# A change to a kernel

A Trainium2 kernel in Tile for eight cores. Each change is traced through the code before it is run; then its result is given, and at the end why.

## The inputs

From the reference program:

~~~python
D_MODEL = 1024
BATCH = 1
SEQ = 512
DEPTH = 1
ATTN_HEADS = 8
ATTN_KV_HEADS = 2
ATTN_GROUP = ATTN_HEADS // ATTN_KV_HEADS
HEAD_DIM = 64
WINDOW = 128
BLOCK = 128
NUM_BUCKETS = 32
MAX_DISTANCE = 128
GLA_HEADS = 4
GLA_KEY_DIM = D_MODEL // 2
GLA_VAL_DIM = D_MODEL
GLA_HEAD_K = GLA_KEY_DIM // GLA_HEADS
GLA_HEAD_V = GLA_VAL_DIM // GLA_HEADS
GLA_GATE_RANK = 16
GLA_GATE_TAU = 16.0
GLA_CHUNK = 64
D_FF = -(-8 * D_MODEL // (3 * 256)) * 256
PLE_DIM = 256
EPS = 1e-6
SPLITS = (ATTN_HEADS * HEAD_DIM, ATTN_KV_HEADS * HEAD_DIM, ATTN_KV_HEADS * HEAD_DIM,
          GLA_KEY_DIM, GLA_KEY_DIM, GLA_VAL_DIM, GLA_GATE_RANK, GLA_VAL_DIM,
          D_MODEL, D_MODEL)
D_IN = (ATTN_HEADS * HEAD_DIM + 2 * ATTN_KV_HEADS * HEAD_DIM + 2 * GLA_KEY_DIM
        + 2 * GLA_VAL_DIM + GLA_GATE_RANK + 2 * D_MODEL)
kernel_name = "hybrid_swa_gla_gated_merge"
_first_inputs = setup_float32
_narrow_inputs = setup_float32
~~~

The reference program's inputs, by name, type and shape, before any split over the cores:

~~~text
x: bfloat16 [1, 512, 1024]
p: bfloat16 [1, 1, 512, 256]
w_in: bfloat16 [1, 1024, 5904]
w_gk2: bfloat16 [1, 16, 512]
b_gk: bfloat16 [1, 512]
sinks: bfloat16 [1, 8]
rel_table: bfloat16 [32, 8]
w_proj_attn: bfloat16 [1, 512, 1024]
w_proj_gla: bfloat16 [1, 1024, 1024]
gla_norm: bfloat16 [1, 256]
w_out: bfloat16 [1, 1024, 1024]
norm_mix: bfloat16 [1, 1024]
norm_ffn: bfloat16 [1, 1024]
w_ffn_in: bfloat16 [1, 1024, 5632]
w_ffn_out: bfloat16 [1, 2816, 1024]
norm_ple: bfloat16 [1, 1024]
w_ple_gate: bfloat16 [1, 1024, 1024]
w_ple: bfloat16 [1, 256, 1024]
norm_final: bfloat16 [1024]
~~~

## The kernel

This version passes the check below.

~~~python
import contextlib
import math
import numpy as np
import ml_dtypes
import concourse.bass as bass
from concourse import mybir
from concourse.libnrt import ArmIdentity, logical_to_physical_core_id
from concourse.kernels.custom_comms.operand import get_peer_info
BF = mybir.dt.bfloat16
F32 = mybir.dt.float32
U16 = mybir.dt.uint16
ACT = mybir.ActivationFunctionType
ALU = mybir.AluOpType
POOL = mybir.EngineType.Pool
GROUPS = [list(range(8))]
ALL = ("core_a", "core_b", "hbm")
TG = ("core_a", "core_b")
LN_EXP = "natural_log_exp_and_others"
EXP_TANH = "exp_and_others"
SILU_TANH = "silu_and_others"
D = 1024
S = 512
EPS = 1e-6
ZMIN = -160.0
FF = 1408
EXT = 384
WINDOW = 4
def input_shard_spec():
    return {
        "p": (None, None, TG, None),
        "w_gk2": (None, None, TG),
        "b_gk": (None, TG),
        "sinks": (None, ALL),
        "rel_table": (None, ALL),
        "w_proj_attn": (None, None, "hbm"),
        "w_proj_gla": (None, None, "hbm"),
        "w_out": (None, "hbm", None),
        "w_ffn_out": (None, "hbm", None),
        "w_ple_gate": (None, None, "hbm"),
        "w_ple": (None, None, "hbm"),
        "norm_final": ("hbm",),
    }
def _bucket(dist):
    if dist < 16:
        return dist
    large = 16 + int(np.float32(np.log(np.float32(dist / 16.0))) / np.float32(math.log(8.0)) * np.float32(16))
    return min(large, 31)
def _onehot():
    t = np.zeros((33, EXT), dtype=np.float32)
    for m in range(EXT):
        dist = 255 - m
        if 0 <= dist < 128:
            t[_bucket(dist), m] = -1.0
        else:
            t[32, m] = 1e30
    return t.astype(ml_dtypes.bfloat16)
def kernel(tc, ins, outs):
    nc = tc.nc
    V, A, PE, G, SP = nc.vector, nc.scalar, nc.tensor, nc.gpsimd, nc.sync
    out = outs[0]
    c_onehot = nc.inline_tensor(_onehot(), name="c_onehot")
    with contextlib.ExitStack() as stk:
        sb = stk.enter_context(tc.sbuf_pool(name="sb", bufs=1))
        rot = stk.enter_context(tc.sbuf_pool(name="rot", bufs=2))
        dr = stk.enter_context(tc.tile_pool(name="dr", bufs=1, space=bass.MemoryType.DRAM))
        pp = stk.enter_context(tc.psum_pool(name="pp", bufs=1))
        stk.enter_context(tc.manual_schedule())
        def T(shape, dt, name):
            return sb.tile(shape, dt, name=name)
        BANKS = {"mm": 4, "acc": 2, "tr": 2}
        def bank(tag="mm", dt=F32, name=None):
            return pp.tile([128, 512 if dt == F32 else 1024], dt, tag=tag, bufs=BANKS[tag], name=name or tag)
        early_cm = tc.sbuf_pool(name="early", bufs=1)
        early = early_cm.__enter__()
        def E(shape, dt, name):
            return early.tile(shape, dt, name=name)
        loads = []
        def wload(dst, src):
            d = SP.dma_start(out=dst, in_=src)
            if len(loads) >= WINDOW:
                tc.add_manual_dep(
                    d.ins, loads[-WINDOW].ins.name,
                    mybir.DependencyInfo(mybir.DependencyClass.Sync, mybir.DependencyReason.DATA), reason="load window",
                )
            loads.append(d)
        def rsqrt(dst, src, scale=1.0):
            A.activation(dst, src, ACT.Ln, bias=epst[:], scale=scale)
            A.activation(dst, dst, ACT.Exp, scale=-0.5)
        x_sb = E([128, 4, D], BF, "x_sb")
        xr = ins["x"][0].rearrange("(t p) d -> p t d", p=128)
        vecA = E([9, 128], BF, "vecA")
        tab = E([32, 1], BF, "tab")
        onehot = E([33, EXT], BF, "onehot")
        w_gk = E([128, 8, 16], BF, "w_gk")
        w_gk2 = E([16, 128], BF, "w_gk2")
        win = ins["w_in"][0].rearrange("(k p) n -> p k n", p=128)
        A.dma_start(out=vecA[0:8, :], in_=ins["norm_mix"][0].rearrange("(k p) -> k p", p=128))
        for t in range(4):
            SP.dma_start(out=x_sb[:, t, :], in_=xr[:, t, :])
        A.preload_act_table_set(LN_EXP)
        zero = T([128, 512], BF, "zero")
        V.memset(zero[:], 0.0)
        epst = T([128, 1], F32, "epst")
        V.memset(epst[:], EPS)
        lnhalf = T([128, 1], F32, "lnhalf")
        V.memset(lnhalf[:], math.log(0.5))
        ident = T([128, 128], BF, "ident")
        G.memset(ident[:], 0.0)
        G.affine_select(out=ident[:], in_=ident[:], compare_op=ALU.not_equal, fill=1.0, base=0, pattern=[[-1, 128]], channel_multiplier=1)
        tabx = E([33, 128], BF, "tabx")
        G.dma_start(out=tab[:], in_=ins["rel_table"][:, :])
        G.dma_start(out=onehot[:], in_=c_onehot[:])
        G.dma_start(out=w_gk2[:], in_=ins["w_gk2"][0])
        G.dma_start(out=vecA[8:9, :], in_=ins["b_gk"][:, :])
        G.memset(tabx[32:33, :], 1.0)
        mask = E([128, 512], BF, "mask")
        dT = E([128, 512], BF, "dT")
        G.memset(dT[:], 0.0)
        G.memset(mask[:], 1.0)
        G.affine_select(out=mask[:], in_=mask[:], compare_op=ALU.is_ge, fill=0.0, base=0, pattern=[[0, 4], [1, 128]], channel_multiplier=-1)
        G.tensor_copy(tabx[0:32, :], tab[:].to_broadcast([32, 128]))
        def warmup(n):
            ps = bank("mm", name="warm")
            for _ in range(n):
                PE.matmul(ps[:], lhsT=zero[:, 0:128], rhs=zero[:], start=True, stop=True)
        SP.dma_start(out=w_gk[:], in_=win[:, :, 2816:2832])
        pid = SP.partition_id()
        hh = SP.snap(pid // 2)
        par = SP.snap(pid % 2)
        kvh = SP.snap(pid // 4)
        def wcols(dst, start, n):
            wload(dst, win[:, :, bass.ds(start, n)])
        w_qk = E([128, 8, 128], BF, "w_qk")
        w_kg = E([128, 8, 128], BF, "w_kg")
        w_qg = E([128, 8, 128], BF, "w_qg")
        w_tm = E([128, 8, 320], BF, "w_tm")
        wcols(w_kg[:], 1280 + hh * 128, 128)
        wcols(w_qg[:], 768 + hh * 128, 128)
        wcols(w_qk[:, :, 0:64], pid * 64, 64)
        wcols(w_qk[:, :, 64:128], 512 + kvh * 64, 64)
        wcols(w_tm[:, :, 0:128], 1792 + pid * 128, 128)
        wcols(w_tm[:, :, 128:192], 640 + kvh * 64, 64)
        wcols(w_tm[:, :, 192:320], 2832 + pid * 128, 128)
        sink_b = E([128, 1], BF, "sink_b")
        SP.dma_start(out=sink_b[:], in_=ins["sinks"][0].partition_broadcast(128))
        vecB = E([18, 128], BF, "vecB")
        SP.dma_start(out=vecB[0:8, :], in_=ins["norm_ffn"][0].rearrange("(k p) -> k p", p=128))
        SP.dma_start(out=vecB[8:16, :], in_=ins["norm_ple"][0].rearrange("(k p) -> k p", p=128))
        SP.dma_start(out=vecB[16:18, :], in_=ins["gla_norm"][0].rearrange("(k p) -> k p", p=128))
        w_ga = T([128, 8, 512], BF, "w_ga")
        w_gg = T([128, 8, 512], BF, "w_gg")
        w_pa = T([128, 4, 512], BF, "w_pa")
        w_pg = T([128, 8, 512], BF, "w_pg")
        p_sb = E([128, 256], BF, "p_sb")
        w_pl = E([128, 2, 512], BF, "w_pl")
        w_o = T([128, 4, D], BF, "w_o")
        w1 = T([128, 8, 2 * FF], BF, "w1")
        nf = T([128, 512], BF, "nf")
        for h in range(4):
            wload(w_ga[:, 2 * h : 2 * h + 2, :], win[:, 2 * h : 2 * h + 2, bass.ds(3856 + par * 512, 512)])
        for h in range(4):
            wload(w_gg[:, 2 * h : 2 * h + 2, :], win[:, 2 * h : 2 * h + 2, bass.ds(4880 + par * 512, 512)])
        wpa_r = ins["w_proj_attn"][0].rearrange("(r p) n -> p r n", p=128)
        for h in range(2):
            wload(w_pa[:, 2 * h : 2 * h + 2, :], wpa_r[:, 2 * h : 2 * h + 2, :])
        wload(p_sb[:], ins["p"][0, 0])
        wload(w_pl[:], ins["w_ple"][0].rearrange("(k p) n -> p k n", p=128))
        wpg_r = ins["w_proj_gla"][0].rearrange("(r p) n -> p r n", p=128)
        for h in range(4):
            wload(w_pg[:, 2 * h : 2 * h + 2, :], wpg_r[:, 2 * h : 2 * h + 2, :])
        wo_r = ins["w_out"][0].rearrange("(k p) n -> p k n", p=128)
        for h in range(4):
            wload(w_o[:, h : h + 1, :], wo_r[:, h : h + 1, :])
        w1r = ins["w_ffn_in"][0].rearrange("(k p) n -> p k n", p=128)
        CH = [(0, 512), (512, 512), (1024, 384)]
        for off, n in CH:
            for base in (0, FF):
                for h in range(4):
                    ks = slice(2 * h, 2 * h + 2)
                    wload(w1[:, ks, base + off : base + off + n], w1r[:, ks, bass.ds(par * FF + 2 * base + off, n)])
        send_a = T([128, 8, 64], BF, "send_a")
        recv_a = T([128, 8, 64], BF, "recv_a")
        send_g = T([128, 8, 65], F32, "send_g")
        recv_g = T([128, 8, 65], F32, "recv_g")
        warmup(4)
        psx = [[bank("tr", BF), bank("tr", BF)], [bank("acc", BF), bank("acc", BF)]]
        def xT(t):
            for k in range(8):
                o = (k % 4) * 256 + (t % 2) * 128
                PE.transpose(psx[t // 2][k // 4][:, o : o + 128], x_sb[:, t, k * 128 : k * 128 + 128], ident[:])
        hT = E([128, 8, S], BF, "hT")
        vecTA = E([128, 8], F32, "vecTA")
        bgk = E([128, 1], F32, "bgk")
        def xev(tp, then=None):
            for k in range(4):
                if k == 1 and then:
                    then()
                for eng, kk in ((V, k), (A, k + 4)):
                    src = psx[tp][kk // 4][:, k * 256 : k * 256 + 256]
                    dst = hT[:, kk, tp * 256 : tp * 256 + 256]
                    if eng is V:
                        V.tensor_scalar(dst, src, vecTA[:, kk : kk + 1], None, ALU.mult)
                    else:
                        A.activation(dst, src, ACT.Copy, scale=vecTA[:, kk : kk + 1])
        ssq = E([128, 4], F32, "ssq")
        rsx = E([128, 4], F32, "rsx")
        rsh = E([128, 4], F32, "rsh")
        hilo = E([128, 4, 2], BF, "hilo")
        def ssq_act(t):
            junk = rot.tile([128, D], BF, tag="junk", bufs=1, name="junk")
            A.activation(junk[:], x_sb[:, t, :], ACT.Square, scale=1.0 / 32.0, accum_out=ssq[:, t : t + 1])
        def ssq_dve(t):
            junk = rot.tile([128, D], BF, tag="junkv", bufs=1, name="junkv")
            V.tensor_tensor_reduce(
                out=junk[:], in0=x_sb[:, t, :], in1=x_sb[:, t, :], scale=1.0 / D, scalar=0.0,
                op0=ALU.mult, op1=ALU.add, accum_out=ssq[:, t : t + 1],
            )
        psv = bank("mm", BF)
        PE.transpose(psv[:, 0:8], vecA[0:8, :], ident[0:8, 0:8])
        V.tensor_copy(vecTA[:], psv[:, 0:8])
        xT(0)
        ssq_act(0)
        xT(1)
        ssq_dve(1)
        ssq_act(2)
        xev(0)
        xT(2)
        xT(3)
        pse = bank("mm")
        PE.matmul(pse[:, 0:EXT], lhsT=tabx[:], rhs=onehot[:], start=True, stop=True)
        ssq_dve(3)
        A.activation(rsx[:], ssq[:], ACT.Ln, bias=epst[:])
        xev(1, lambda: A.activation(rsx[:], rsx[:], ACT.Exp, scale=-0.5))
        psk = bank("mm")
        pskg = bank("mm")
        def half(tp, w, ps):
            for k in range(8):
                c = slice(tp * 256, tp * 256 + 256)
                PE.matmul(ps[:, c], lhsT=w[:, k, :], rhs=hT[:, k, c], start=k == 0, stop=k == 7)
        half(0, w_gk, psk[0:16, :])
        half(0, w_kg, pskg)
        V.tensor_copy(hilo[:, :, 0], rsx[:])
        V.tensor_tensor(hilo[:, :, 1], rsx[:], hilo[:, :, 0], ALU.subtract)
        V.tensor_scalar(rsh[:], rsx[:], 0.5, None, ALU.mult)
        half(1, w_gk, psk[0:16, :])
        gkT = E([16, S], BF, "gkT")
        V.tensor_copy(gkT[:], psk[0:16, :])
        psr = bank("mm")
        for t in range(4):
            for i in range(2):
                PE.matmul(psr[:, t * 128 : t * 128 + 128], lhsT=hilo[:, t, i : i + 1].to_broadcast([128, 128]), rhs=ident[:], start=i == 0, stop=i == 1)
        def projT(w, ks, ps):
            for k in ks:
                PE.matmul(ps[:], lhsT=w[:, k, :], rhs=hT[:, k, :], start=k == 0, stop=k == 7)
        psz = bank("mm")
        PE.matmul(psz[:], lhsT=w_gk2[:], rhs=gkT[:], start=True, stop=True)
        psb = bank("tr", BF)
        PE.transpose(psb[:, 0:9], vecA[:], ident[0:9, 0:9])
        half(1, w_kg, pskg)
        rsB = E([128, S], F32, "rsB")
        A.activation(rsB[:], psr[:], ACT.Copy)
        gpid = G.partition_id()
        ghh = G.snap(gpid // 2)
        hT_own = E([128, 8, 128], BF, "hT_own")
        G.tensor_copy(hT_own[:], hT[:, :, bass.ds(ghh * 128, 128)])
        rso_h = T([128, 1], F32, "rso_h")
        G.tensor_copy(rso_h[:], rsh[:, bass.ds(ghh, 1)])
        sink = E([128, 1], F32, "sink")
        nsink = E([128, 1], F32, "nsink")
        G.tensor_copy(sink[:], sink_b[:])
        G.tensor_scalar(nsink[:], sink[:], -1.0, None, ALU.mult)
        V.tensor_copy(bgk[:], psb[:, 8:9])
        zc = rot.tile([128, S], F32, tag="dd", bufs=7, name="zc")
        V.tensor_tensor(zc[:], psz[:], rsB[:], ALU.mult)
        az = E([128, S], F32, "az")
        A.activation(az[:], zc[:], ACT.Abs, bias=bgk[:])
        A.activation(az[:], az[:], ACT.Exp, scale=-1.0)
        A.activation(az[:], az[:], ACT.Ln, bias=1.0)
        A.preload_act_table_set(EXP_TANH)
        zd = E([128, S], F32, "zd")
        kgT = E([128, S], BF, "kgT")
        qgT = E([128, S], BF, "qgT")
        qaT = E([64, S], BF, "qaT")
        kaT = E([64, S], BF, "kaT")
        gc = E([128, S], F32, "gc")
        V.tensor_scalar(zd[:], zc[:], bgk[:], ZMIN, ALU.add, ALU.max)
        V.tensor_tensor(kgT[:], pskg[:], rsB[:], ALU.mult)
        ext = E([128, EXT], BF, "ext")
        V.tensor_copy(ext[:], pse[:, 0:EXT])
        V.tensor_scalar(zd[:], zd[:], 0.0, None, ALU.min)
        V.tensor_tensor_scan(gc[:], zd[:], az[:], 0.0, ALU.add, ALU.subtract)
        scr = dr.tile([128 * EXT], BF, name="scr")
        G.dma_start(out=scr[:].rearrange("(p n) -> p n", p=128), in_=ext[:])
        nbias = E([128, 256], BF, "nbias")
        sap = scr[:]
        G.dma_start(out=nbias[:], in_=bass.AP(tensor=sap.tensor, offset=sap.offset + 127, ap=[[EXT - 1, 128], [1, 256]]))
        psqg = bank("mm")
        projT(w_qg, range(8), psqg)
        psq = bank("mm")
        projT(w_qk, range(8), psq)
        def gdiff(h, eng):
            nb = S // (2 * h)
            gv = gc[:].rearrange("p (b two h) -> p b two h", two=2, h=h)
            dd = rot.tile([128, S], F32, tag="dd", bufs=7, name="dd")
            dv = dd[:].rearrange("p (b two h) -> p b two h", two=2, h=h)
            ref = gv[:, :, 0, h - 1 : h].to_broadcast([128, nb, h])
            eng.tensor_tensor(dv[:, :, 0, :], ref, gv[:, :, 0, :], ALU.subtract)
            eng.tensor_tensor(dv[:, :, 1, :], gv[:, :, 1, :], ref, ALU.subtract)
            return dd
        def gexp(dd, h, scale=1.0 / 16.0):
            ee = rot.tile([128, S], BF, tag="ee", bufs=3, name="ee")
            A.activation(ee[:], dd[:], ACT.Exp, scale=scale)
            return ee
        def gmul(ee, h):
            f = E([128, S], BF, f"f{h}")
            fv = f[:].rearrange("p (b two h) -> p b two h", two=2, h=h)
            ev = ee[:].rearrange("p (b two h) -> p b two h", two=2, h=h)
            kv = kgT[:].rearrange("p (b two h) -> p b two h", two=2, h=h)
            qv = qgT[:].rearrange("p (b two h) -> p b two h", two=2, h=h)
            V.tensor_tensor(fv[:, :, 0, :], ev[:, :, 0, :], kv[:, :, 0, :], ALU.mult)
            V.tensor_tensor(fv[:, :, 1, :], ev[:, :, 1, :], qv[:, :, 1, :], ALU.mult)
            return f
        gv16 = gc[:].rearrange("p (b h) -> p b h", h=16)
        dd0 = rot.tile([128, S], F32, tag="dd", bufs=7, name="dd0")
        V.tensor_tensor(dd0[:].rearrange("p (b h) -> p b h", h=16), gv16, gv16[:, :, 7:8].to_broadcast([128, 32, 16]), ALU.subtract)
        dd256 = gdiff(256, G)
        dd128 = gdiff(128, G)
        dd64 = gdiff(64, G)
        dd32 = gdiff(32, G)
        dd16 = gdiff(16, V)
        V.scalar_tensor_tensor(qgT[:], psqg[:], 128.0 ** -0.5, rsB[:], ALU.mult, ALU.mult)
        fq = E([128, S], BF, "fq")
        fk = E([128, S], BF, "fk")
        A.activation(fq[:], dd0[:], ACT.Exp, scale=1.0 / 16.0)
        A.activation(fk[:], dd0[:], ACT.Exp, scale=-1.0 / 16.0)
        ns = E([128, 4, 256], F32, "ns")
        nm = E([128, 4], F32, "nm")
        rsum = E([128, 4], F32, "rsum")
        es = E([128, 4], F32, "es")
        rden = E([128, 4], F32, "rden")
        pr = E([128, 4, 256], BF, "pr")
        prT = E([128, 8, 128], BF, "prT")
        va = E([128, 4, 192], BF, "va")
        so = E([128, 4, 128], F32, "so")
        def tm(t):
            ps = bank("acc" if t < 2 else "tr")
            for k in range(8):
                PE.matmul(ps[:, 0:192], lhsT=hT[:, k, t * 128 : t * 128 + 128], rhs=w_tm[:, k, 0:192], start=k == 0, stop=k == 7)
            A.activation(va[:, t, :], ps[:, 0:192], ACT.Copy, scale=rsx[:, t : t + 1])
        pss = [None] * 4
        def score(n):
            lo = 128 if n == 0 else 0
            pss[n] = pss[n - 2][:, 256:512] if n > 1 else bank("acc")
            PE.matmul(pss[n][:, lo:256], lhsT=qaT[:, n * 128 : n * 128 + 128], rhs=kaT[:, (n - 1) * 128 + lo : (n + 1) * 128], start=True, stop=True)
        def soft(n):
            lo = 128 if n == 0 else 0
            V.tensor_tensor_reduce(
                out=ns[:, n, lo:256], in0=pss[n][:, lo:256], in1=nbias[:, lo:256], scale=1.0, scalar=nsink[:],
                op0=ALU.add, op1=ALU.min, accum_out=nm[:, n : n + 1],
            )
            A.activation(pr[:, n, lo:256], ns[:, n, lo:256], ACT.Exp, bias=nm[:, n : n + 1], scale=-1.0, accum_out=rsum[:, n : n + 1])
        ee16 = gexp(dd16, 16)
        V.tensor_tensor(fk[:], fk[:], kgT[:], ALU.mult)
        V.tensor_tensor(fq[:], fq[:], qgT[:], ALU.mult)
        f16 = gmul(ee16, 16)
        ee256 = gexp(dd256, 256)
        f256 = gmul(ee256, 256)
        ee128 = gexp(dd128, 128)
        tm(0)
        f128 = gmul(ee128, 128)
        tm(1)
        V.scalar_tensor_tensor(qaT[:], psq[0:64, :], -0.125, rsB[0:64, :], ALU.mult, ALU.mult)
        V.tensor_tensor(kaT[:], psq[64:128, :], rsB[64:128, :], ALU.mult)
        ee64 = gexp(dd64, 64)
        f64 = gmul(ee64, 64)
        tm(2)
        ee32 = gexp(dd32, 32)
        f32_ = gmul(ee32, 32)
        tm(3)
        for n in range(4):
            score(n)
        soft(0)
        soft(1)
        sga = T([128, 512], BF, "sga")
        sgg = T([128, 512], BF, "sgg")
        def gate(w, s):
            ps = bank("mm")
            for k in range(8):
                PE.matmul(ps[:], lhsT=hT_own[:, k, :], rhs=w[:, k, :], start=k == 0, stop=k == 7)
            A.activation(s[:], ps[:], ACT.Tanh, scale=rso_h[:])
        col = stk.enter_context(contextlib.ExitStack())
        cc = col.enter_context(tc.collective(replica_groups=GROUPS, shared_outs=[recv_a[:], recv_g[:]], sems=2, stream="ea"))
        sem_a, sem_g = cc.sems
        aT = E([128, 4, 4, 128], BF, "aT")
        psd = bank("mm", name="psd")
        for j in range(4):
            b = 128 * j
            PE.matmul(psd[:, b : b + 128], lhsT=fk[:, b : b + 128], rhs=fq[:, b : b + 128], start=True, stop=True)
            for c in range(4):
                o = 32 * c
                PE.matmul(psd[o : o + 16, b + o + 16 : b + o + 32], lhsT=f16[:, b + o : b + o + 16], rhs=f16[:, b + o + 16 : b + o + 32], start=True, stop=True)
            for c in range(2):
                o = 64 * c
                PE.matmul(psd[o : o + 32, b + o + 32 : b + o + 64], lhsT=f32_[:, b + o : b + o + 32], rhs=f32_[:, b + o + 32 : b + o + 64], start=True, stop=True)
            PE.matmul(psd[0:64, b + 64 : b + 128], lhsT=f64[:, b : b + 64], rhs=f64[:, b + 64 : b + 128], start=True, stop=True)
        ps1 = bank("mm", name="ps1")
        for b in range(2):
            PE.matmul(ps1[:, b * 128 : b * 128 + 128], lhsT=f128[:, 256 * b : 256 * b + 128], rhs=f128[:, 256 * b + 128 : 256 * b + 256], start=True, stop=True)
        ps2 = bank("mm", name="ps2")
        for j in range(2):
            PE.matmul(ps2[:, j * 256 : j * 256 + 256], lhsT=f256[:, j * 128 : j * 128 + 128], rhs=f256[:, 256:512], start=True, stop=True)
        V.copy_predicated(dT[:], mask[:].bitcast(U16), psd[:])
        A.activation(aT[:].rearrange("p j i n -> p (j i) n")[:, 1:12:10, :], ps1[:, 0:256].rearrange("p (a n) -> p a n", a=2), ACT.Copy)
        A.activation(aT[:, 0:2, 2:4, :], ps2[:].rearrange("p (j i t) -> p j i t", j=2, i=2), ACT.Copy)
        soft(2)
        soft(3)
        def og(half):
            ps = bank("mm")
            for t in (2 * half, 2 * half + 1):
                o = (t % 2) * 128
                for k in range(8):
                    PE.matmul(ps[:, o : o + 128], lhsT=hT[:, k, t * 128 : t * 128 + 128], rhs=w_tm[:, k, 192:320], start=k == 0, stop=k == 7)
            e = rot.tile([128, 2, 128], F32, tag="oge", name="oge")
            for t in (2 * half, 2 * half + 1):
                A.activation(e[:, t % 2, :], ps[:, (t % 2) * 128 : (t % 2) * 128 + 128], ACT.Tanh, scale=rsh[:, t : t + 1])
            hs = slice(2 * half, 2 * half + 2)
            V.scalar_tensor_tensor(so[:, hs, :], e[:], 1.0, ps[:, 0:256].rearrange("p (i n) -> p i n", i=2), ALU.add, ALU.mult)
        sgd = send_g[:, :, 0:64].bitcast(BF).rearrange("p (t w) n -> p t w n", w=2)
        sgw = send_g[:].rearrange("p (t w) n -> p t w n", w=2)
        def glao(half):
            ps = bank("acc")
            for i in (2 * half, 2 * half + 1):
                c = slice((i % 2) * 128, (i % 2) * 128 + 128)
                for j in range(i + 1):
                    lhs = dT[:, i * 128 : i * 128 + 128] if j == i else aT[:, j, i, :]
                    PE.matmul(ps[:, c], lhsT=lhs, rhs=va[:, j, 0:128], start=j == 0, stop=j == i)
            hs = slice(2 * half, 2 * half + 2)
            for i in (2 * half, 2 * half + 1):
                c = slice((i % 2) * 128, (i % 2) * 128 + 128)
                V.scalar_tensor_tensor(sgd[:, i, 0, :], ps[:, c], rsx[:, i : i + 1], so[:, i, :], ALU.mult, ALU.mult)
            for i in (2 * half, 2 * half + 1):
                c = slice((i % 2) * 128, (i % 2) * 128 + 128)
                junk = rot.tile([128, 128], BF, tag="junk2", name="junk2")
                A.activation(junk[:], ps[:, c], ACT.Square, scale=1.0 / 16.0, accum_out=send_g[:, 2 * i, 64:65])
            (G if half == 0 else V).tensor_copy(sgw[:, hs, 1, :], sgw[:, hs, 0, :])
        og(0)
        V.tensor_scalar(es[:], nm[:], sink[:], None, ALU.add)
        A.activation(es[:], es[:], ACT.Exp)
        og(1)
        glao(0)
        glao(1)
        inc_g = cc.remote_dma_broadcast_einops(recv_g[:], send_g[:], remote_sem=sem_g, rearrange="R P S F -> S P R F")
        V.tensor_tensor(es[:], es[:], rsum[:], ALU.add)
        V.reciprocal(rden[:], es[:])
        pst = bank("tr", BF)
        for n in range(4):
            for j in range(2):
                if n == 0 and j == 0:
                    continue
                PE.transpose(pst[:, (2 * n + j) * 128 : (2 * n + j + 1) * 128], pr[:, n, j * 128 : j * 128 + 128], ident[:])
        V.tensor_copy(prT[:, 1:8, :], pst[:, 128:1024].rearrange("p (a b) -> p a b", b=128))
        psB = bank("acc", BF)
        PE.transpose(psB[:, 0:18], vecB[:], ident[0:18, 0:18])
        pso = bank("mm")
        for n in range(4):
            for i in range(1 if n == 0 else 0, 2):
                PE.matmul(pso[:, n * 64 : n * 64 + 64], lhsT=prT[:, 2 * n + i, :], rhs=va[:, n - 1 + i, 128:192], start=(i == 0 or n == 0), stop=i == 1)
        sav = send_a[:].rearrange("p (t w) n -> p t w n", w=2)
        for w in range(2):
            V.tensor_tensor(
                sav[:, :, w, :], pso[:, 0:256].rearrange("p (t n) -> p t n", t=4),
                rden[:].unsqueeze(2).to_broadcast([128, 4, 64]), ALU.mult,
            )
        inc_a = cc.remote_dma_broadcast_einops(recv_a[:], send_a[:], remote_sem=sem_a, rearrange="R P S F -> S P R F")
        vecTB = T([128, 18], F32, "vecTB")
        V.tensor_copy(vecTB[:, 0:16], psB[:, 0:16])
        V.tensor_scalar(vecTB[:, 16:18], psB[:, 16:18], 0.5, None, ALU.mult)
        gate(w_ga, sga)
        gate(w_gg, sgg)
        A.preload_act_table_set(LN_EXP)
        cc.wait_inc(sem_g, inc_g, acquire=[recv_g[:]])
        cc.wait_inc(sem_a, inc_a, acquire=[recv_a[:]])
        col.close()
        pw = T([128, 512], BF, "pw")
        pT = E([128, 256], BF, "pT")
        x_own = T([128, D], BF, "x_own")
        G.tensor_copy(x_own[:], x_sb[:, bass.ds(ghh, 1), :].rearrange("p t d -> p (t d)"))
        pst = bank("tr", BF)
        for k in range(2):
            PE.transpose(pst[:, k * 128 : k * 128 + 128], p_sb[:, k * 128 : k * 128 + 128], ident[:])
        V.tensor_copy(pT[:], pst[:, 0:256])
        ps = bank("acc")
        for k in range(2):
            PE.matmul(ps[:], lhsT=pT[:, k * 128 : k * 128 + 128], rhs=w_pl[:, k, :], start=k == 0, stop=k == 1)
        V.tensor_scalar(pw[:], ps[:], 0.5, None, ALU.mult)
        rg = T([128, 4], F32, "rg")
        rgv = recv_g[:].rearrange("p (h w) n -> p h w n", w=2)
        rgd = recv_g[:, :, 0:64].bitcast(BF)
        V.tensor_tensor(rg[:], rgv[:, :, 0, 64], rgv[:, :, 1, 64], ALU.add)
        rsqrt(rg[:], rg[:])
        early_cm.__exit__(None, None, None)
        late = stk.enter_context(tc.tile_pool(name="late", bufs=1, reuse_waits="tile"))
        def L(shape, dt, name):
            return late.tile(shape, dt, name=name)
        w2 = L([128, 11, D], BF, "w2")
        w2r = ins["w_ffn_out"][0].rearrange("(k p) n -> p k n", p=128)
        for f in range(11):
            wload(w2[:, f : f + 1, :], w2r[:, f : f + 1, :])
        w_pgt = L([128, 8, 512], BF, "w_pgt")
        wpgt_r = ins["w_ple_gate"][0].rearrange("(k p) n -> p k n", p=128)
        for h in range(4):
            wload(w_pgt[:, 2 * h : 2 * h + 2, :], wpgt_r[:, 2 * h : 2 * h + 2, :])
        wload(nf[:], ins["norm_final"][:].partition_broadcast(128))
        send_1 = L([128, D], BF, "send_1")
        recv_1 = L([128, D], BF, "recv_1")
        send_2 = L([128, D], BF, "send_2")
        recv_2 = L([128, D], BF, "recv_2")
        send_f = L([128, 257], F32, "send_f")
        recv_f = L([128, 8, 257], F32, "recv_f")
        G.memset(recv_f[:], 1.0)
        dg = L([128, 4, 128], BF, "dg")
        for h in range(4):
            if h < 2:
                V.tensor_scalar(dg[:, h, :], ident[:], rg[:, h : h + 1], None, ALU.mult)
            else:
                A.activation(dg[:, h, :], ident[:], ACT.Copy, scale=rg[:, h : h + 1])
        pot = [bank("mm", name="pot") for _ in range(2)]
        for h in range(4):
            for w in range(2):
                PE.matmul(pot[w][:, h * 128 : h * 128 + 128], lhsT=rgd[:, 2 * h + w, :], rhs=dg[:, h, :], start=True, stop=True)
        ogT = L([128, 2, 4, 128], BF, "ogT")
        A.activation(ogT[:, 0, :, :], pot[0][:].rearrange("p (h n) -> p h n", h=4), ACT.Copy, scale=vecTB[:, 16:17])
        V.tensor_scalar(ogT[:, 1, :, :], pot[1][:].rearrange("p (h n) -> p h n", h=4), vecTB[:, 17:18], None, ALU.mult)
        oaT = L([128, 512], BF, "oaT")
        pst = bank("tr", BF)
        rav = recv_a[:].rearrange("p r n -> p (r n)")
        for k in range(4):
            PE.transpose(pst[:, k * 128 : k * 128 + 128], rav[:, k * 128 : k * 128 + 128], ident[:])
        V.tensor_copy(oaT[:], pst[:, 0:512])
        ya = T([128, 512], F32, "ya")
        psa = bank("acc", name="psa")
        for k in range(4):
            PE.matmul(psa[:], lhsT=oaT[:, k * 128 : k * 128 + 128], rhs=w_pa[:, k, :], start=k == 0, stop=k == 3)
        V.scalar_tensor_tensor(ya[:], sga[:], 1.0, psa[:], ALU.add, ALU.mult)
        mx = L([128, 512], BF, "mx")
        mT = L([128, 512], BF, "mT")
        yg = rot.tile([128, 512], F32, tag="sg", name="yg")
        psg = [bank("mm", name="psg") for _ in range(2)]
        for c in range(2):
            cs = slice(256 * c, 256 * c + 256)
            for w in range(2):
                for h in range(4):
                    PE.matmul(psg[c][:, 0:256], lhsT=ogT[:, w, h, :], rhs=w_pg[:, 2 * h + w, cs], start=(w, h) == (0, 0), stop=(w, h) == (1, 3))
            V.scalar_tensor_tensor(yg[:, cs], sgg[:, cs], 1.0, psg[c][:, 0:256], ALU.add, ALU.mult)
            V.tensor_tensor(mx[:, cs], ya[:, cs], yg[:, cs], ALU.add)
        pst = bank("tr", BF)
        for k in range(4):
            PE.transpose(pst[:, k * 128 : k * 128 + 128], mx[:, k * 128 : k * 128 + 128], ident[:])
            if k == 1:
                warmup(2)
            if k % 2 == 1:
                A.activation(mT[:, (k - 1) * 128 : (k + 1) * 128], pst[:, (k - 1) * 128 : (k + 1) * 128], ACT.Copy, scale=0.5)
        def peer_arms(cc, parts):
            for arm in tc.SwitchCoreId([POOL], n=128):
                me = arm.logical % 8
                peer = ArmIdentity(logical_to_physical_core_id(arm.logical - me + (me ^ 1)), n=128)
                m = get_peer_info(arm.pa, peer.pa).peer_dma_mask
                assert bin(m).count("1") == 16
                for dst, src, sem in parts:
                    cc.remote_dma(dst, src, remote_sem=sem, pid=peer.pa.pnc, routing_id=peer.pa.rid, dma_engine_mask=m)
        HALF = [slice(0, 512), slice(512, 1024)]
        x1 = L([128, D], BF, "x1")
        t1 = L([128, D], BF, "t1")
        ps_o = [bank("acc"), bank("acc")]
        for kp in range(2):
            for h in range(2):
                for k in (2 * kp, 2 * kp + 1):
                    PE.matmul(ps_o[h][:], lhsT=mT[:, k * 128 : k * 128 + 128], rhs=w_o[:, k, HALF[h]], start=k == 0, stop=k == 3)
        with tc.collective(replica_groups=GROUPS, shared_outs=[recv_1[:]], sems=2, stream="e1") as cc:
            A.activation(send_1[:, HALF[0]], ps_o[0][:], ACT.Copy)
            V.tensor_copy(send_1[:, HALF[1]], ps_o[1][:])
            peer_arms(cc, [(recv_1[:, HALF[h]], send_1[:, HALF[h]], cc.sems[h]) for h in range(2)])
            for h in range(2):
                V.tensor_tensor(t1[:, HALF[h]], ps_o[h][:], x_own[:, HALF[h]], ALU.add)
            for h in range(2):
                cc.wait_inc(cc.sems[h], 16, acquire=[recv_1[:, HALF[h]]])
        warmup(10)
        def join(t, recv, b, h):
            V.tensor_tensor(b[:, HALF[h]], t[:, HALF[h]], recv[:, HALF[h]], ALU.add)
        def bT(b, hx, k0, k1, gain_col, eng):
            pst = bank("tr", BF)
            for k in range(k0, k1):
                PE.transpose(pst[:, (k - k0) * 128 : (k - k0 + 1) * 128], b[:, k * 128 : k * 128 + 128], ident[:])
            g = gain_col
            if eng is A:
                for k in range(k0, k1):
                    A.activation(hx[:, k, :], pst[:, (k - k0) * 128 : (k - k0 + 1) * 128], ACT.Copy, scale=vecTB[:, g + k : g + k + 1])
            else:
                V.tensor_tensor(
                    hx[:, k0:k1, :], pst[:, 0 : (k1 - k0) * 128].rearrange("p (k n) -> p k n", n=128),
                    vecTB[:, g + k0 : g + k1].unsqueeze(2).to_broadcast([128, k1 - k0, 128]), ALU.mult,
                )
        def sumsq(b, cols, acc):
            junk = rot.tile([128, D], BF, tag="junk", bufs=1, name="junk")
            n = cols.stop - cols.start
            A.activation(junk[:, 0:n], b[:, cols], ACT.Square, scale=1.0 / 32.0, accum_out=acc)
        h1 = L([128, 8, 128], BF, "h1")
        r1 = L([128, 1], F32, "r1")
        for h in range(2):
            join(t1, recv_1, x1, h)
            bT(x1, h1, 4 * h, 4 * h + 4, 0, A if h == 0 else V)
        sumsq(x1, slice(0, D), r1[:])
        rsqrt(r1[:], r1[:])
        A.preload_act_table_set(SILU_TANH)
        at = L([128, FF], BF, "at")
        acts = []
        def glu(ci):
            off, n = CH[ci]
            pg = bank("mm", name="pg")
            pu = bank("mm", name="pu")
            for k in range(8):
                PE.matmul(pg[:, 0:n], lhsT=h1[:, k, :], rhs=w1[:, k, off : off + n], start=k == 0, stop=k == 7)
            sg = rot.tile([128, 512], F32, tag="sg", name="sg")
            A.activation(sg[:, 0:n], pg[:, 0:n], ACT.Silu, scale=r1[:])
            for k in range(8):
                PE.matmul(pu[:, 0:n], lhsT=h1[:, k, :], rhs=w1[:, k, FF + off : FF + off + n], start=k == 0, stop=k == 7)
            ac = rot.tile([128, 512], BF, tag="ac", name="ac")
            V.scalar_tensor_tensor(ac[:, 0:n], pu[:, 0:n], r1[:], sg[:, 0:n], ALU.mult, ALU.mult)
            acts.append(ac)
        def actT(ci):
            off, n = CH[ci]
            pst = bank("tr", BF)
            for k in range(n // 128):
                PE.transpose(pst[:, k * 128 : k * 128 + 128], acts[ci][:, k * 128 : k * 128 + 128], ident[:])
            A.activation(at[:, off : off + n], pst[:, 0:n], ACT.Copy)
        ps_2 = [bank("acc"), bank("acc")]
        PIECE = [slice(0, 512), slice(512, 768), slice(768, 1024)]
        def ps_piece(i):
            return ps_2[i][:, 0 : PIECE[i].stop - PIECE[i].start]
        def down(i, fs):
            for f in fs:
                PE.matmul(ps_piece(i), lhsT=at[:, f * 128 : f * 128 + 128], rhs=w2[:, f, PIECE[i]], start=f == 0, stop=f == 10)
        x2 = L([128, D], BF, "x2")
        t2 = L([128, D], BF, "t2")
        glu(0)
        glu(1)
        actT(0)
        glu(2)
        A.preload_act_table_set(LN_EXP)
        actT(1)
        down(0, range(0, 8))
        actT(2)
        h2 = L([128, 8, 128], BF, "h2")
        q2 = L([128, 3], F32, "q2")
        rh = L([128, 1], F32, "rh")
        xp = L([128, 512], BF, "xp")
        vpar = V.snap(V.partition_id() % 2)
        def send_piece(cc, i):
            c = PIECE[i]
            A.activation(send_2[:, c], ps_piece(i), ACT.Copy)
            peer_arms(cc, [(recv_2[:, c], send_2[:, c], cc.sems[i])])
            V.tensor_tensor(t2[:, c], ps_piece(i), x1[:, c], ALU.add)
            cc.wait_inc(cc.sems[i], 16, acquire=[recv_2[:, c]])
        def join2(i):
            V.tensor_tensor(x2[:, PIECE[i]], t2[:, PIECE[i]], recv_2[:, PIECE[i]], ALU.add)
        with tc.collective(replica_groups=GROUPS, shared_outs=[recv_2[:]], sems=3, stream="e2") as cc:
            ps_2.append(bank("mm", name="ps_2c"))
            down(1, range(0, 7))
            down(0, range(8, 11))
            send_piece(cc, 0)
            down(1, range(7, 11))
            join2(0)
            send_piece(cc, 1)
            down(2, range(0, 6))
            bT(x2, h2, 0, 4, 8, V)
            sumsq(x2, PIECE[0], q2[:, 0:1])
            down(2, range(6, 11))
            V.tensor_tensor(q2[:, 0:1], q2[:, 0:1], epst[:], ALU.add)
            join2(1)
            send_piece(cc, 2)
        ps_p = [bank("mm", name="ps_p") for _ in range(2)]
        def ple(c, ks):
            for k in ks:
                PE.matmul(ps_p[c][:, 0:256], lhsT=h2[:, k, :], rhs=w_pgt[:, k, 256 * c : 256 * c + 256], start=k == 0, stop=k == 7)
        bT(x2, h2, 4, 6, 8, V)
        sumsq(x2, PIECE[1], q2[:, 1:2])
        V.tensor_tensor(q2[:, 0:1], q2[:, 0:1], q2[:, 1:2], ALU.add)
        for c in range(2):
            ple(c, range(0, 6))
        join2(2)
        bT(x2, h2, 6, 8, 8, V)
        sumsq(x2, PIECE[2], q2[:, 2:3])
        A.activation(rh[:], q2[:, 2:3], ACT.Ln, bias=q2[:, 0:1])
        A.activation(rh[:], rh[:], ACT.Exp, scale=-0.5, bias=lnhalf[:])
        A.preload_act_table_set(EXP_TANH)
        V.tensor_tensor(xp[:], pw[:], x2[:, bass.ds(vpar * 512, 512)], ALU.add)
        for c in range(2):
            ple(c, range(6, 8))
        th = L([128, 512], BF, "th")
        x3 = L([128, 512], BF, "x3")
        fs = L([128, 2], F32, "fs")
        send_fb = send_f[:].bitcast(BF)
        with tc.collective(replica_groups=GROUPS, shared_outs=[recv_f[:]], sems=1, stream="ef") as cc:
            (s,) = cc.sems
            for c in range(2):
                cs = slice(256 * c, 256 * c + 256)
                A.activation(th[:, cs], ps_p[c][:, 0:256], ACT.Tanh, scale=rh[:])
                V.tensor_tensor(th[:, cs], th[:, cs], pw[:, cs], ALU.mult)
                V.tensor_tensor(x3[:, cs], th[:, cs], xp[:, cs], ALU.add)
                V.tensor_tensor(send_fb[:, cs], x3[:, cs], nf[:, cs], ALU.mult)
            for c in range(2):
                cs = slice(256 * c, 256 * c + 256)
                junk = rot.tile([128, D], BF, tag="junk", bufs=1, name="junk")
                A.activation(junk[:, 0:256], x3[:, cs], ACT.Square, scale=1.0 / 32.0, accum_out=fs[:, c : c + 1])
            V.tensor_tensor(send_f[:, 256:257], fs[:, 0:1], fs[:, 1:2], ALU.add)
            for arm in tc.SwitchCoreId([POOL], n=128):
                me = arm.logical % 8
                root = ArmIdentity(logical_to_physical_core_id(arm.logical - me), n=128)
                m = get_peer_info(arm.pa, root.pa).peer_dma_mask
                for part in (slice(0, 128), slice(128, 257)):
                    cc.remote_dma(recv_f[:, me, part], send_f[:, part], remote_sem=s, pid=root.pa.pnc, routing_id=root.pa.rid, dma_engine_mask=m)
                if me == 0:
                    tot = 0
                    for r in range(8):
                        src = ArmIdentity(logical_to_physical_core_id(arm.logical + r), n=128)
                        tot += bin(get_peer_info(src.pa, arm.pa).peer_dma_mask).count("1")
                    cc.wait_inc(s, 2 * tot, acquire=[recv_f[:]])
        A.preload_act_table_set(LN_EXP)
        rf = L([128, 4], F32, "rf")
        rq = recv_f[:].rearrange("p (t w) n -> p t w n", w=2)
        V.tensor_tensor(rf[:], rq[:, :, 0, 256], rq[:, :, 1, 256], ALU.add)
        rsqrt(rf[:], rf[:])
        ot = L([128, 4, D], BF, "ot")
        for t in range(4):
            o = ot[:, t, :].rearrange("p (w n) -> p w n", w=2)
            i = recv_f[:].bitcast(BF)[:, 2 * t : 2 * t + 2, 0:512]
            if t == 1:
                A.activation(o, i, ACT.Copy, scale=rf[:, t : t + 1])
                A.dma_start(out=out[0, t * 128 : t * 128 + 128, :], in_=ot[:, t, :])
            else:
                V.tensor_scalar(o, i, rf[:, t : t + 1], None, ALU.mult)
                SP.dma_start(out=out[0, t * 128 : t * 128 + 128, :], in_=ot[:, t, :])
~~~

## The check

Each version is built for the chip and then run in the instruction-level simulator with its race detector on. The run must end, and the outputs must be finite and agree with the reference within bounds. A version can fail by a data race, a semaphore race, a deadlock, NaN or inf, wrong values, a read of memory that it has not written, or a refusal by the build. The simulator fills memory that was never written with NaN and refuses most reads of bytes that still belong to an earlier tile. Tile gives a tile its slot at its first write; tiles of one tag take their slots in the order in which the code first writes them, while other ready work may be reordered; a deadlock over slots is found when the kernel is built.

## Change 1, to the kernel above

~~~diff
--- before.py
+++ after.py
@@ -112,6 +112,8 @@
         G.dma_start(out=onehot[:], in_=c_onehot[:])
         G.dma_start(out=w_gk2[:], in_=ins["w_gk2"][0])
         G.dma_start(out=vecA[8:9, :], in_=ins["b_gk"][:, :])
+        sink_b = E([128, 1], BF, "sink_b")
+        G.dma_start(out=sink_b[:], in_=ins["sinks"][0].partition_broadcast(128))
         G.memset(tabx[32:33, :], 1.0)
         mask = E([128, 512], BF, "mask")
         dT = E([128, 512], BF, "dT")
@@ -119,6 +121,10 @@
         G.memset(mask[:], 1.0)
         G.affine_select(out=mask[:], in_=mask[:], compare_op=ALU.is_ge, fill=0.0, base=0, pattern=[[0, 4], [1, 128]], channel_multiplier=-1)
         G.tensor_copy(tabx[0:32, :], tab[:].to_broadcast([32, 128]))
+        sink = E([128, 1], F32, "sink")
+        nsink = E([128, 1], F32, "nsink")
+        G.tensor_copy(sink[:], sink_b[:])
+        G.tensor_scalar(nsink[:], sink[:], -1.0, None, ALU.mult)
         def warmup(n):
             ps = bank("mm", name="warm")
             for _ in range(n):
@@ -141,8 +147,6 @@
         wcols(w_tm[:, :, 0:128], 1792 + pid * 128, 128)
         wcols(w_tm[:, :, 128:192], 640 + kvh * 64, 64)
         wcols(w_tm[:, :, 192:320], 2832 + pid * 128, 128)
-        sink_b = E([128, 1], BF, "sink_b")
-        SP.dma_start(out=sink_b[:], in_=ins["sinks"][0].partition_broadcast(128))
         vecB = E([18, 128], BF, "vecB")
         SP.dma_start(out=vecB[0:8, :], in_=ins["norm_ffn"][0].rearrange("(k p) -> k p", p=128))
         SP.dma_start(out=vecB[8:16, :], in_=ins["norm_ple"][0].rearrange("(k p) -> k p", p=128))
@@ -242,6 +246,10 @@
         V.tensor_copy(hilo[:, :, 0], rsx[:])
         V.tensor_tensor(hilo[:, :, 1], rsx[:], hilo[:, :, 0], ALU.subtract)
         V.tensor_scalar(rsh[:], rsx[:], 0.5, None, ALU.mult)
+        ext = E([128, EXT], BF, "ext")
+        V.tensor_copy(ext[:], pse[:, 0:EXT])
+        scr = dr.tile([128 * EXT], BF, name="scr")
+        G.dma_start(out=scr[:].rearrange("(p n) -> p n", p=128), in_=ext[:])
         half(1, w_gk, psk[0:16, :])
         gkT = E([16, S], BF, "gkT")
         V.tensor_copy(gkT[:], psk[0:16, :])
@@ -263,12 +271,11 @@
         ghh = G.snap(gpid // 2)
         hT_own = E([128, 8, 128], BF, "hT_own")
         G.tensor_copy(hT_own[:], hT[:, :, bass.ds(ghh * 128, 128)])
+        nbias = E([128, 256], BF, "nbias")
+        sap = scr[:]
+        G.dma_start(out=nbias[:], in_=bass.AP(tensor=sap.tensor, offset=sap.offset + 127, ap=[[EXT - 1, 128], [1, 256]]))
         rso_h = T([128, 1], F32, "rso_h")
         G.tensor_copy(rso_h[:], rsh[:, bass.ds(ghh, 1)])
-        sink = E([128, 1], F32, "sink")
-        nsink = E([128, 1], F32, "nsink")
-        G.tensor_copy(sink[:], sink_b[:])
-        G.tensor_scalar(nsink[:], sink[:], -1.0, None, ALU.mult)
         V.tensor_copy(bgk[:], psb[:, 8:9])
         zc = rot.tile([128, S], F32, tag="dd", bufs=7, name="zc")
         V.tensor_tensor(zc[:], psz[:], rsB[:], ALU.mult)
@@ -285,15 +292,8 @@
         gc = E([128, S], F32, "gc")
         V.tensor_scalar(zd[:], zc[:], bgk[:], ZMIN, ALU.add, ALU.max)
         V.tensor_tensor(kgT[:], pskg[:], rsB[:], ALU.mult)
-        ext = E([128, EXT], BF, "ext")
-        V.tensor_copy(ext[:], pse[:, 0:EXT])
         V.tensor_scalar(zd[:], zd[:], 0.0, None, ALU.min)
         V.tensor_tensor_scan(gc[:], zd[:], az[:], 0.0, ALU.add, ALU.subtract)
-        scr = dr.tile([128 * EXT], BF, name="scr")
-        G.dma_start(out=scr[:].rearrange("(p n) -> p n", p=128), in_=ext[:])
-        nbias = E([128, 256], BF, "nbias")
-        sap = scr[:]
-        G.dma_start(out=nbias[:], in_=bass.AP(tensor=sap.tensor, offset=sap.offset + 127, ap=[[EXT - 1, 128], [1, 256]]))
         psqg = bank("mm")
         projT(w_qg, range(8), psqg)
         psq = bank("mm")
@@ -369,18 +369,27 @@
         tm(0)
         f128 = gmul(ee128, 128)
         tm(1)
-        V.scalar_tensor_tensor(qaT[:], psq[0:64, :], -0.125, rsB[0:64, :], ALU.mult, ALU.mult)
-        V.tensor_tensor(kaT[:], psq[64:128, :], rsB[64:128, :], ALU.mult)
         ee64 = gexp(dd64, 64)
         f64 = gmul(ee64, 64)
         tm(2)
         ee32 = gexp(dd32, 32)
         f32_ = gmul(ee32, 32)
         tm(3)
-        for n in range(4):
-            score(n)
-        soft(0)
-        soft(1)
+        def og(half):
+            ps = bank("mm")
+            for t in (2 * half, 2 * half + 1):
+                o = (t % 2) * 128
+                for k in range(8):
+                    PE.matmul(ps[:, o : o + 128], lhsT=hT[:, k, t * 128 : t * 128 + 128], rhs=w_tm[:, k, 192:320], start=k == 0, stop=k == 7)
+            e = rot.tile([128, 2, 128], F32, tag="oge", name="oge")
+            for t in (2 * half, 2 * half + 1):
+                A.activation(e[:, t % 2, :], ps[:, (t % 2) * 128 : (t % 2) * 128 + 128], ACT.Tanh, scale=rsh[:, t : t + 1])
+            hs = slice(2 * half, 2 * half + 2)
+            V.scalar_tensor_tensor(so[:, hs, :], e[:], 1.0, ps[:, 0:256].rearrange("p (i n) -> p i n", i=2), ALU.add, ALU.mult)
+        og(0)
+        og(1)
+        V.scalar_tensor_tensor(qaT[:], psq[0:64, :], -0.125, rsB[0:64, :], ALU.mult, ALU.mult)
+        V.tensor_tensor(kaT[:], psq[64:128, :], rsB[64:128, :], ALU.mult)
         sga = T([128, 512], BF, "sga")
         sgg = T([128, 512], BF, "sgg")
         def gate(w, s):
@@ -409,22 +418,11 @@
         ps2 = bank("mm", name="ps2")
         for j in range(2):
             PE.matmul(ps2[:, j * 256 : j * 256 + 256], lhsT=f256[:, j * 128 : j * 128 + 128], rhs=f256[:, 256:512], start=True, stop=True)
+        for n in range(4):
+            score(n)
         V.copy_predicated(dT[:], mask[:].bitcast(U16), psd[:])
         A.activation(aT[:].rearrange("p j i n -> p (j i) n")[:, 1:12:10, :], ps1[:, 0:256].rearrange("p (a n) -> p a n", a=2), ACT.Copy)
         A.activation(aT[:, 0:2, 2:4, :], ps2[:].rearrange("p (j i t) -> p j i t", j=2, i=2), ACT.Copy)
-        soft(2)
-        soft(3)
-        def og(half):
-            ps = bank("mm")
-            for t in (2 * half, 2 * half + 1):
-                o = (t % 2) * 128
-                for k in range(8):
-                    PE.matmul(ps[:, o : o + 128], lhsT=hT[:, k, t * 128 : t * 128 + 128], rhs=w_tm[:, k, 192:320], start=k == 0, stop=k == 7)
-            e = rot.tile([128, 2, 128], F32, tag="oge", name="oge")
-            for t in (2 * half, 2 * half + 1):
-                A.activation(e[:, t % 2, :], ps[:, (t % 2) * 128 : (t % 2) * 128 + 128], ACT.Tanh, scale=rsh[:, t : t + 1])
-            hs = slice(2 * half, 2 * half + 2)
-            V.scalar_tensor_tensor(so[:, hs, :], e[:], 1.0, ps[:, 0:256].rearrange("p (i n) -> p i n", i=2), ALU.add, ALU.mult)
         sgd = send_g[:, :, 0:64].bitcast(BF).rearrange("p (t w) n -> p t w n", w=2)
         sgw = send_g[:].rearrange("p (t w) n -> p t w n", w=2)
         def glao(half):
@@ -443,13 +441,14 @@
                 junk = rot.tile([128, 128], BF, tag="junk2", name="junk2")
                 A.activation(junk[:], ps[:, c], ACT.Square, scale=1.0 / 16.0, accum_out=send_g[:, 2 * i, 64:65])
             (G if half == 0 else V).tensor_copy(sgw[:, hs, 1, :], sgw[:, hs, 0, :])
-        og(0)
-        V.tensor_scalar(es[:], nm[:], sink[:], None, ALU.add)
-        A.activation(es[:], es[:], ACT.Exp)
-        og(1)
+        soft(0)
         glao(0)
         glao(1)
         inc_g = cc.remote_dma_broadcast_einops(recv_g[:], send_g[:], remote_sem=sem_g, rearrange="R P S F -> S P R F")
+        for n in range(1, 4):
+            soft(n)
+        V.tensor_scalar(es[:], nm[:], sink[:], None, ALU.add)
+        A.activation(es[:], es[:], ACT.Exp)
         V.tensor_tensor(es[:], es[:], rsum[:], ALU.add)
         V.reciprocal(rden[:], es[:])
         pst = bank("tr", BF)
~~~

### Trace

1. Hunks in order.
   - `sink_b` is loaded on the GpSimd queue instead of SP; `sink` and `nsink` are computed earlier on GpSimd.
   - `ext`, `scr` and its store move up behind `rsh`; the `nbias` load moves behind `hT_own`.
   - `qaT`/`kaT` move behind `og(0)`, `og(1)`, whose definition and calls move up (tag mm, tag oge).
   - The four `score(n)` move behind `ps2` (tag acc).
   - `soft(0)` now stands before `glao(0)`; `soft(1)` to `soft(3)`, then the `es` sum and Exp, stand after `inc_g`.

2. Sinks. Who writes `sink_b` before `G.tensor_copy(sink[:], sink_b[:])`? The new `G.dma_start` does, under the same name, and Tile tracks that dependency. It is a plain [128, 1] copy into SBUF. `nsink` reads `sink`, and its readers come far later. GpSimd touches only SBUF here, so this closes.

3. Bias path. `pse` is written by the matmul over `tabx` and `onehot`, before `V.tensor_copy(ext[:], pse[:, 0:EXT])`. VectorE may read PSUM. The store into `scr` precedes the shifted load. The Trainium skill page on DMA says queue order does not order two DMAs, so a completion wait is needed; both go through the tile `scr`, so the dependency is traced. The last address is 127 + 127*383 + 255 = 49023, below 128*384 = 49152. In bounds.

4. Tag mm, four slots. Before `og(0)`, the accumulators `psk`, `pskg`, `psr`, `psz` and `psqg` all have earlier consumers, and `pse` is freed earlier than before. `psq` remains live until `kaT`. Can two og banks and `psd` fit? `psq`, og0, og1 and `psd` make four. `ps1` then needs one freed: og0 is freed by its two Tanh reads and the `so` write, none of which needs `ps1`. `ps2` can take the slot of og1 or `psq`. No cycle.

5. Operands of og. `rsh`, `hT`, `w_tm[:, :, 192:320]` and `so` exist before the new position. Tag oge has two slots and two calls. Tanh is in the EXP_TANH set already loaded. This closes.

6. Tag acc, two slots (`"acc": 2`). `tm(0)` and `tm(1)` take both and are freed by the `va` activations. Then `pss[n] = pss[n - 2][:, 256:512] if n > 1 else bank("acc")` gives:
   - n=0: bank X, columns 128:256.
   - n=1: bank Y, columns 0:256.
   - n=2: bank X, columns 256:512.
   - n=3: bank Y, columns 256:512.

   So X has readers `soft(0)` and `soft(2)`, and Y has `soft(1)` and `soft(3)`. Each score is a complete single matmul, so clearing written-bits for a later half harms no open sum.

7. Can `glao(0)` get an acc slot? Its `ps = bank("acc")` is first written by the i=0 matmul on TensorE. X is free only after `soft(2)`, Y only after `soft(3)`; `soft(0)` alone frees neither. VectorE's written order is now: `soft(0)`; the two `sgd` operations of `glao(0)`, which read `ps[:, c]`; those of `glao(1)` and its `sgw` copy; then `soft(1)`, `soft(2)`, `soft(3)`.

8. Following it: the `glao(0)` matmul waits for the release of X or Y; that release waits for `soft(2)` or `soft(3)`; these stand on VectorE behind `V.scalar_tensor_tensor(sgd[:, 0, 0, :], ps[:, c], ...)`; that waits for the same matmul. A closed cycle. In the old order all four `soft` calls preceded `glao(0)`, so both banks could be freed first.

9. Does reordering break the cycle? `soft(2)` needs only the scores, `nbias` and `nsink`, so it is ready work; a scheduler free to lift it over `sgd` would escape. The code, however, opens `tc.manual_schedule()`, which points to the written order per engine. The builder's exact behaviour under it is not printed. ScalarE has the same shape: the Squares of `glao(0)` precede the Exp of `soft(1)`.

10. The tail: `es` reads `nm` and `rsum` after all `soft` calls, and `pr` is transposed after them. Values would be right if the order ran.

11. Weighing: the bias, sink and mm moves close. The slot cycle on tag acc is met on every schedule that keeps the written VectorE order, and would be found when the kernel is built. The forecast is a deadlock, with reordering of ready work as the remaining doubt.

Verdict before the run: it deadlocks (chance of passing: 17 in 100).

### Result

The version deadlocked.

~~~text
concourse.bass_interp.DeadlockException: Deadlock detected!
Tile acc_605 (needed by I-606, InstMatmult from kernel.py::434) is waiting for a slot of tag 'acc' (without tag= or offset=, a tile's tag is its name) of pool 'pp' (bufs=2); all of that tag's slots are held by acc_594, acc_596.
If the tiles on a line above must be live at the same time, raise bufs= for their tag or give some of them another tag.
Core 0, ins I-607, InstMatmult from kernel.py::434 deadlocked waiting for instruction I-606, InstMatmult from kernel.py::434 to start in instruction I-607
Core 0, ins I-608, InstMatmult from kernel.py::434 deadlocked waiting for instruction I-607, InstMatmult from kernel.py::434 to start in instruction I-608
Core 0, ins I-609, InstTensorScalarPtr from kernel.py::438 deadlocked waiting for instruction I-606, InstMatmult from kernel.py::434 to complete in instruction I-609
Core 0, ins I-609, InstTensorScalarPtr from kernel.py::438 deadlocked waiting for instruction I-608, InstMatmult from kernel.py::434 to complete in instruction I-609
Core 0, ins I-610, InstTensorScalarPtr from kernel.py::438 deadlocked waiting for instruction I-609, InstTensorScalarPtr from kernel.py::438 to start in instruction I-610
Core 0, ins I-612, InstActivation from kernel.py::442 deadlocked waiting for instruction I-610, InstTensorScalarPtr from kernel.py::438 to complete in instruction I-612
Core 0, ins I-612, InstActivation from kernel.py::442 deadlocked waiting for instruction I-609, InstTensorScalarPtr from kernel.py::438 to complete in instruction I-612
Core 0, ins I-614, InstActivation from kernel.py::442 deadlocked waiting for i
~~~

## Trying a fix

Steps 7 and 8 found it: acc_605, needed by `glao(0)`'s matmul I-606 (line 434), finds `acc` held by acc_594 and acc_596, the score banks. I-609 (line 438) waits for I-606 ahead of the later `soft` calls. Scores need banks outside `acc`; `tr` is idle after `tm(3)`.

~~~diff
--- before.py
+++ after.py
@@ -351,5 +351,5 @@
         def score(n):
             lo = 128 if n == 0 else 0
-            pss[n] = pss[n - 2][:, 256:512] if n > 1 else bank("acc")
+            pss[n] = pss[n - 2][:, 256:512] if n > 1 else bank("tr")
             PE.matmul(pss[n][:, lo:256], lhsT=qaT[:, n * 128 : n * 128 + 128], rhs=kaT[:, (n - 1) * 128 + lo : (n + 1) * 128], start=True, stop=True)
         def soft(n):
~~~

The scores reuse the two `tr` banks after the `va` activations of `tm(2)` and `tm(3)`. `glao(0)` and `glao(1)` then take the `acc` banks that `tm(0)` and `tm(1)` released. The next `tr` tile is `pst`, which follows every `soft` call, so no new cycle arises. PSUM stays at eight banks. The `mm` sequence also closes; the remaining risk is a second fault from the moved bias path or collective. Chance of passing: 90 in 100.

The patched version passed the check.

The run confirms that the deadlock is gone and that the moved hunks pass together; none was tested alone, and the patched version was not run on a chip. The patch cures the cycle and keeps the change. It adds a wait: the first transposes into `pst` now wait until `soft(2)` frees a `tr` bank. By the code, giving the `glao` sums `tr` instead would also break the cycle, untested.

## Why change 1 failed

A tile is given a slot at its first write, and a slot returns only after the last access to the tile that holds it. While the score tiles hold both `acc` slots when `glao(0)` asks for one, at least one score bank must therefore have its second `soft` call, in VectorE's written order, ahead of the first consumer of `glao(0)`'s tile. In the first kernel all four `soft` calls precede `glao(0)`, so both score banks could be released before its first matmul.

On a chip. The build stops while the instructions are being ordered, so no program exists and nothing reaches a chip.

The trace in hindsight. The forecast was right. Steps 6 to 8 decided it, and they hold.

Step 7 leaves out that `glao(1)` asks for an `acc` slot too, which the cycle does not need.

Step 9 left open whether ready work could be lifted over the `sgd` writes. The message settles that it was not, for both score banks are still held when `glao(0)` asks for a slot. The step is wrong that ScalarE has the same shape: the Exp of each `soft` call reads `ns` in SBUF and holds no score bank, so only VectorE's order closes the cycle. The reading of `tc.manual_schedule()` was an inference from the name, and the result agrees with it. The closings of steps 2 to 5 fit the patched version, which keeps those moves and passes. No second fault showed.

To carry over. When a change moves the last reader of a PSUM bank behind another request for the same tag, list the tag's holders and check, in each engine's written order, that enough of them are released before the new request's own consumers.
